# A change to a kernel

A Trainium2 kernel in raw Bass. Each change is traced through the code before it is run; then its result is given, and at the end why.

## The inputs

From the reference program:

~~~python
D_MODEL = 1024
BATCH = 1
SEQ = 256
DEPTH = 1
HEAD_DIM = 64
BLK = 128
NEG_INF = -1e30
SWA_WINDOW = 128
A_Q_HEADS = 4
A_KV_HEADS = 2
A_GROUP = A_Q_HEADS // A_KV_HEADS
A_COLS = (A_Q_HEADS + 2 * A_KV_HEADS) * HEAD_DIM
DILATED_PAIRS = ((128, 1), (512, 4), (2048, 16))
B_N_GROUPS = len(DILATED_PAIRS)
B_HEADS_PER_GROUP = 4
B_HEADS = B_N_GROUPS * B_HEADS_PER_GROUP
B_COLS = 3 * B_HEADS * HEAD_DIM
SEQ_ALIGN = BLK * max(d for _, d in DILATED_PAIRS)
C_HEADS = 8
C_NOPE = 64
C_ROPE = 32
C_V = 64
Q_LORA = 256
KV_LORA = 128
ROPE_THETA = 10000.0
C_COLS = Q_LORA + KV_LORA + C_ROPE
N_IN = A_COLS + B_COLS + C_COLS
D_MIX = A_Q_HEADS * HEAD_DIM + B_HEADS_PER_GROUP * HEAD_DIM + C_HEADS * C_V
N_BUCKETS = 32
MAX_DISTANCE = 2048
N_BIAS_HEADS = A_Q_HEADS + B_HEADS
N_GROUPS = 4
EXPERTS_PER_GROUP = 8
N_EXPERTS = N_GROUPS * EXPERTS_PER_GROUP
TOP_K = 2
D_EXPERT = 256
ROW_BLK = 256
DEEPNORM_ALPHA = (2 * DEPTH) ** 0.25
DEEPNORM_BETA = (8 * DEPTH) ** -0.25
def setup_inputs(seed=0):
    out = dict(first_inputs(seed))
    for name, value in second_inputs(seed + 1).items():
        if name != "x":
            out[name + "_2"] = value
    return out
def setup_inputs(seed=0):
    import zlib
    import numpy as np
    out = dict(_drawn_inputs(seed))
    spreads = {}
    factors = {'sinks': 7.357,
     'rel_bias': 2.99,
     'mla_q_norm': 4.641,
     'b_route_group': 4.45,
     'gqa_q_norm_2': 8.0,
     'gqa_k_norm_2': 8.0,
     'mem_norm_2': 8.0,
     'diff_lambda_2': 2.882,
     'diff_subln_2': 8.0,
     'b_route_expert': 2.982}
    for name, (base, spread) in spreads.items():
        noise = np.random.default_rng([zlib.crc32(name.encode()), seed]).standard_normal(out[name].shape)
        drawn = base * np.exp(spread * noise) if base else spread * noise
        out[name] = __import__('jax').numpy.asarray(drawn.astype(out[name].dtype))
    for name, factor in factors.items():
        out[name] = (out[name] * factor).astype(out[name].dtype)
    return out
~~~

## The kernel

This version passes the check below. Parts that the changes do not touch are left out, as marked.

~~~python
import math
from contextlib import ExitStack
import numpy as np
import concourse.bass as bass
from concourse import mybir
F32 = mybir.dt.float32
BF16 = mybir.dt.bfloat16
F32R = mybir.dt.float32r
I32 = mybir.dt.int32
ALU = mybir.AluOpType
ACT = mybir.ActivationFunctionType
X = mybir.AxisListType.X
P = 128
T = 256
D = 1024
KC = D // P
# ... lines 17 to 21 left out
HD = 64
# ... lines 23 to 29 left out
BIAS_HEADS = A_HEADS + B_HEADS * B_GROUPS
VALS = 3 * P - 1
GROUPS, PER_GROUP = 4, 8
EXPERTS = GROUPS * PER_GROUP
# ... lines 34 to 37 left out
PLACES = P // AT_ONCE
BUNCHES = EXPERTS // AT_ONCE
ROUNDS = T // PLACES
ABSENT = -1024.0
LAYERS = 2
D_HEADS, G_HEADS, M_HEADS = 6, 6, 4
TILES2 = 24
V_TILES = (6, 7, 8, 16)
GATE_TILES = (9, 10, 11, 17, 18, 19, 22, 23)
LAMBDA_INIT = [0.8 - 0.6 * math.exp(-0.3 * l) for l in range(LAYERS)]
_WIDTHS = [("ident", P), ("swap", P), ("headsum", P), ("before", P), ("cos_lin", T), ("sin_lin", T),
           ("cos_ax", T), ("sin_ax", T), ("causal", P), ("cos_c", 2 * HALF), ("sin_c", 2 * HALF),
           ("places", T), ("first32", EXPERTS), ("round_from", (ROUNDS - 1) * BUNCHES)]
CONST = {}
_at = 0
for _name, _w in _WIDTHS:
# ... lines 54 to 56 left out
def constants():
# ... lines 58 to 62 left out
    c["swap"] = (partner[:, None] == p[None, :]).astype(f)
# ... lines 64 to 70 left out
    c["cos_lin"], c["sin_lin"] = np.cos(lin), np.sin(lin) * sign
    place = np.where((p % HD < 32)[:, None], (t // 64)[None, :], (t % 64)[None, :]).astype(f)
    ax = (place * own).astype(f)
    c["cos_ax"], c["sin_ax"] = np.cos(ax), np.sin(ax) * sign
# ... lines 75 to 77 left out
    c["cos_c"], c["sin_c"] = np.cos(ang).reshape(P, -1), np.sin(ang).reshape(P, -1)
    c["places"] = np.broadcast_to(t[None, :], (P, T))
# ... lines 80 to 82 left out
    table = np.concatenate([np.asarray(c[n], f).reshape(P, -1) for n, _ in _WIDTHS], axis=1)
# ... lines 84 to 92 left out
    for g, dil in enumerate(DILATIONS):
# ... lines 94 to 101 left out
ITEMS += [f"bunch{b}_{k}" for b in range(BUNCHES) for k in range(3 * AT_ONCE)]
LOAD_ORDER2 = [0, 1, 2, 3, 4, 7, 8, 6, 9, 10, 5, 11]
for _l in range(LAYERS):
    ITEMS += [f"in{_l}_{n}" for n in LOAD_ORDER2] + [f"out{_l}_{s}" for s in range(4)]
ITEM = {name: n for n, name in enumerate(ITEMS)}
# ... lines 107 to 112 left out
PIECES = {f"bunch{b}_{k}": 2 for b in range(BUNCHES) for k in range(GATE_UP)}
def slot_of(n):
    if n < FIRST_EXPERT:
        return n % MIXERS_RING
    return EXPERT_SLOTS[(n - FIRST_EXPERT) % EXPERT_RING] if n < FIRST2 else (n - FIRST2) % MIXERS_RING
def bunch_item(b, j):
# ... lines 119 to 125 stand in the diff
    jobs = [("xt", k) for k in range(4)] + [("bias",), ("cnat", 0), ("cnat", 1), ("vec",)]
    jobs += [("tile1", n) for n in range(4)]
    jobs += [("ct",), ("tile1", 4), ("ckt",), ("avn",), ("cq", 0, 0), ("cq", 0, 1), ("cq", 1, 0), ("cq", 1, 1)]
    jobs += [("tile1", 5)] + [("ck", k) for k in range(4)] + [("cv", 0), ("cv", 1)]
    jobs += [("tile1", 10)] + [("cqt", k) for k in range(4)] + [("tile1", 11)]
    turns.append((jobs, None))
# ... lines 132 to 136 left out
    for n, s in enumerate(steps):
# ... lines 138 to 143 left out
    jobs = [("y1", s, tt) for s, tt in Y_ORDER]
    jobs += [("mv", 0, 0), ("mv", 0, 1)]
    jobs += [("x1t", k) for k in range(4)] + [("logit",), ("logitT",), ("mv", 1, 0), ("mv", 1, 1), ("rank",)]
    turns.append((jobs, None))
    turns.append(([], "experts"))
    for l in range(LAYERS):
        jobs = [("xt2", l, tt, half) for tt in range(2) for half in range(2)]
        for n in range(6):
            jobs.append(("tile2", l, n))
            if n >= 1:
                jobs.append(("swap", l, n - 1))
        turns.append((jobs, None))
# ... lines 156 to 158 left out
        before, behind = ([[] for _ in range(len(steps) + 2)] for _ in range(2))
        before[0].append(("swap", l, 5))
        for n, own in enumerate(tiles):
            for t in own:
                if 12 <= t <= 15:
                    behind[n + 1].append(("hsq", l, t))
                    before[n + 2].append(("swap", l, t))
                if t in V_TILES:
                    behind[n + 1].append(("vn", l, t))
        for n in range(3):
            behind[6 + 2 * n].append(("hso", l, n))
        for n, s in enumerate(steps):
            turns.append((before[n] + [("tile2", l, t) for t in tiles[n]] + behind[n], s))
        turns += [([], None), ([], None)]
# ... lines 173 to 179 stand in the diff
    return sum(BY_DVE[m] == BY_DVE[n] for m in range(n + 1))
STEPS = [s for _, s in TURNS if isinstance(s, tuple)]
STEP = {s: n for n, s in enumerate(STEPS)}
S_JOBS = {"A": 1, "B": 3, "C": 1, "D": 2, "G": 1, "M": 1}
T_JOBS = {"A": 1, "B": 3, "C": 1, "D": 1, "G": 1, "M": 1}
# ... lines 185 to 190 left out
def outputs_together():
    groups = []
    for n, (kind, l, h) in enumerate(STEPS):
# ... lines 194 to 199 left out
OUT_OF = {n: g for g, steps in enumerate(OUTS) for n in steps}
# ... lines 201 to 204 left out
LONG = ("tile1", "bv", "mk", "tile2")
S_OWNER = [n for n, s in enumerate(STEPS) for _ in range(S_JOBS[s[0]])]
def item_of(job):
    kind = job[0]
# ... lines 209 to 215 left out
    if kind == "y1":
        return [f"w_out{job[1]}"]
    if kind in ("mk", "mv"):
        return [f"mem_{kind[1]}{job[1]}"]
    if kind == "tile2":
        return [f"in{job[1]}_{job[2] // 2}"]
    if kind == "y2":
        return [f"out{job[1]}_{job[2]}"]
    return []
LAST_JOB = {}
for _n, _job in enumerate(JOBS):
# ... lines 227 to 230 left out
OF_TILES, OF_ITEMS = ("tile1", "tile2"), ("bv", "y1", "y2")
SPLITS = []
for _job in JOBS:
# ... lines 234 to 236 left out
SPLIT = {what: n for n, what in enumerate(SPLITS)}
UNIT_OWNER = [n for n, what in enumerate(SPLITS) for _ in range(1 if what[0] in OF_TILES else 2)]
def units_before(split):
    return UNIT_OWNER.index(split)
def users(split):
    what = SPLITS[split]
    return [JOB[what]] if what[0] in OF_TILES else [JOB[what + (tt,)] for tt in range(2)]
def freed_by(split):
    before = [UNIT_OWNER[u - UNITS] for u, owner in enumerate(UNIT_OWNER) if owner == split and u >= UNITS]
# ... lines 246 to 249 left out
OPENING = [SPLIT[("tile1", 0)]] + [SPLIT[("tile2", l, 0)] for l in range(LAYERS)]
# ... lines 251 to 253 left out
for _n in range(len(SPLITS)):
# ... lines 255 to 261 left out
    if SPLITS[_n] == ("y1", 2):
        _at = max(_at, JOB[("mk", 0, 0)])
# ... lines 264 to 270 left out
MIX_PARTS = [[(4, 8), (0, 3), (3, 4)]] + [[(0, 7), (7, 8)]] * LAYERS
# ... lines 272 to 275 left out
def build(nc, ins, out):
    ctx = ExitStack()
    with ctx:
        def sb(name, shape, dt=F32):
            return ctx.enter_context(nc.sbuf_tensor(name, shape, dt))
        def sem(name):
            return ctx.enter_context(nc.semaphore(name))
# ... lines 283 to 299 left out
        bias = sb("bias", [P, BIAS_HEADS * T])
# ... lines 301 to 308 left out
        router_w = sb("router_w", [P, KC * (GROUPS + EXPERTS)])
        router = router_w[:, :].rearrange("p (k n) -> p k n", k=KC)
# ... lines 311 to 314 left out
        def c_(name):
            a, b = CONST[name]
            return const[:, a:b]
        ident, swap, headsum, before = c_("ident"), c_("swap"), c_("headsum"), c_("before")
# ... lines 319 to 339 left out
        tile3 = tiles[:, :].rearrange("p (n t) -> p n t", n=TILES2)
# ... lines 341 to 343 left out
        bias3 = bias[:, :].rearrange("p (h t) -> p h t", h=BIAS_HEADS)
# ... lines 345 to 348 left out
        post_row = bias[:, 0:2048].rearrange("p (n d) -> p n d", n=2)
# ... lines 350 to 355 left out
        w_uq = bias[:, 1024:2560].rearrange("p (k n) -> p k n", k=2)
        w_ukv = bias[:, 2560:3584]
# ... lines 358 to 373 left out
        beyond_ring = {12: bias[:, 2048:4096], 13: probsT[:, :], 14: mixT[:, :], 15: xT[:, :], 16: k_c[:, :]}
# ... lines 375 to 396 left out
        sub_g = col(2)
        stats4 = ln_stats.rearrange("p (t c s) -> p t c s", t=2, c=2)
        mv3 = ln_mv.rearrange("p (t s) -> p t s", t=2)
        bucket_sb, rel_sb = probsT[0:N_BUCKETS, 0:VALS + 1], probsT[0:N_BUCKETS, 384:384 + BIAS_HEADS]
        unseen_sb, bias_sb = probsT[0:BIAS_HEADS, 512:512 + VALS], probsT[0:BIAS_HEADS, 1024:1024 + VALS]
# ... lines 402 to 407 stand in the diff
        def exp_tile(n):
            m = GATE_TILES.index(n)
            return k_c[:, T * m:T * m + T]
        rt = [0]
        def rcol(n):
# ... lines 413 to 421 left out
        chosen, gates, rank = rcol(64), rcol(64), rcol(64)
# ... lines 423 to 425 left out
        rank3 = rank.rearrange("p (t e) -> p t e", t=2)
# ... lines 427 to 431 left out
        loaded = [sem(f"loaded{s}") for s in range(EXPERT_RING)]
        x_in, const_in, vec_in, small_in = sem("x_in"), sem("const_in"), sem("vec_in"), sem("small_in")
        const_rest_in = sem("const_rest_in")
        ln1_in, ln2_in, post_in = sem("ln1_in"), sem("ln2_in"), sem("post_in")
        table_in, bias_out, bias_in, mem_in = sem("table_in"), sem("bias_out"), sem("bias_in"), sem("mem_in")
        bias_b_in = sem("bias_b_in")
        p_ready = sem("p_ready")
        p_act, p_dve = sem("p_act"), sem("p_dve")
        setup = sem("setup")
        c_sums, c_rstd, c_scaled = sem("c_sums"), sem("c_rstd"), sem("c_scaled")
        qc_roped, kc_roped = sem("qc_roped"), sem("kc_roped")
        scores, maxed, exped = sem("scores"), sem("maxed"), sem("exped")
        normed, turned, turned_out = sem("normed"), sem("turned"), sem("turned_out")
        o_ready, o_out = sem("o_ready"), sem("o_out")
        mem_sum, mem_scaled = sem("mem_sum"), sem("mem_scaled")
        ln_var, ln_rstd, ln_done = sem("ln_var"), sem("ln_rstd"), sem("ln_done")
        route_dif, route_exp, route_m, route_x = sem("route_dif"), sem("route_exp"), sem("route_m"), sem("route_x")
        chosen_done, routed = sem("chosen_done"), sem("routed")
        placed, gathered_ready, gathered_out = sem("placed"), sem("gathered_ready"), sem("gathered_out")
        back_ready, back_out = sem("back_ready"), sem("back_out")
        gu_half = sem("gu_half")
        gu_ready, gate_exped, hidden_done = sem("gu_ready"), sem("gate_exped"), sem("hidden_done")
        hT_ready, hT_out = sem("hT_ready"), sem("hT_out")
        y_ready, y0_out, y1_out, summed = sem("y_ready"), sem("y0_out"), sem("y1_out"), sem("summed")
        more_in, more_down_in, more_used = sem("more_in"), sem("more_down_in"), sem("more_used")
        moe_done = sem("moe_done")
        x_scaled = sem("x_scaled")
# ... lines 459 to 464 stand in the diff
        highs, lows = sem("highs"), sem("lows")
        x_highs, x_lows, mix_highs, mix_lows = sem("x_highs"), sem("x_lows"), sem("mix_highs"), sem("mix_lows")
# ... lines 467 to 474 stand in the diff
        def hsq_nth(l, n):
            order = [j[2] for j in JOBS if j[0] == "hsq" and j[1] == l]
            return l * len(order) + order.index(n) + 1
        block = ctx.enter_context(nc.Block())
        @block.sync
        def _(sp):
            def source(name):
# ... lines 482 to 492 left out
                if name[:2] == "b_":
                    at = A_COLS + 768 * "qkv".index(name[2]) + 256 * int(name[3])
# ... lines 495 to 498 left out
                if name[:4] == "mem_":
                    at = 256 * "kv".index(name[4])
# ... lines 501 to 515 left out
            def free_for_experts(n):
# ... lines 517 to 533 left out
                elif k == 15:
                    sp.wait_ge(p_ready, JOB[("logit",)] + 1)
                elif k == 16:
                    sp.wait_ge(p_ready, JOB[("mv", 1, 1)] + 1)
                else:
                    sp.wait_ge(p_ready, JOB[("y1", 3, 1)] + 1)
# ... lines 540 to 544 left out
            def load_expert(n):
# ... lines 546 to 549 left out
                if j < GATE_UP:
                    half = j // AT_ONCE
                    for m, name in enumerate(("w_expert_gate", "w_expert_up")):
# ... lines 553 to 560 left out
            for n in range(FIRST_EXPERT):
# ... lines 562 to 564 left out
                if n == 2:
                    sp.dma_start(const[:, P:N_CONST], ins["const_table"][:, P:N_CONST]).then_inc(const_rest_in, 16)
                    sp.wait_ge(p_dve, taken(JOB[("bias",)]))
# ... lines 568 to 609 left out
        def _(pool):
# ... lines 611 to 633 left out
            pool.wait_ge(p_ready, JOB[("cv", 1)] + 1)
            pool.dma_start(bias3[:, A_HEADS:BIAS_HEADS, :], shifted_rows(A_HEADS, BIAS_HEADS - A_HEADS)
                           ).then_inc(bias_b_in, 16)
            pool.wait_ge(p_ready, JOB[("mt", 3)] + 1)
            for n, name in enumerate(("ln1_g", "ln1_b")):
                pool.dma_start(ln_row[:, n, :], ins[name][0].partition_broadcast(P)).then_inc(ln1_in, 16)
            pool.wait_ge(ln_done, 2)
            for n, name in enumerate(("ln2_g", "ln2_b")):
                pool.dma_start(ln_row[:, n, :], ins[name][0].partition_broadcast(P)).then_inc(ln2_in, 16)
# ... lines 643 to 648 stand in the diff
                pe.wait_ge(loaded[slot_of(ITEM[name])], all_loaded(ITEM[name]))
            def product(dst, left, right, first, last):
                pe.matmul(dst, left[0], right[0], start=first, stop=False)
                pe.matmul(dst, left[0], right[1], start=False, stop=False)
                return pe.matmul(dst, left[1], right[0], start=False, stop=last)
# ... lines 654 to 662 left out
            def natural_product(dst, job, low, order, waits):
# ... lines 664 to 666 left out
                for k in order:
                    if k in waits:
                        pe.wait_ge(mix_lows, waits[k])
                    mm = product(dst[:, 0:COLS], (a_high3[:, k, own], low[:, k, own]), [a[:, k, :] for a in w],
                                 k == order[0], k == order[-1])
                return mm
            def output_product(dst, job, phase):
                order = [k for a, b in MIX_PARTS[phase] for k in range(a, b)]
                waits = {a: mix_part(phase, n) for n, (a, b) in enumerate(MIX_PARTS[phase])}
                return natural_product(dst, job, mix_low3, order, waits if job[-2:] == (0, 0) else {})
            def from_act(job):
                pe.wait_ge(p_act, taken(JOB[job]))
            def from_dve(job):
                pe.wait_ge(p_dve, taken(JOB[job]))
# ... lines 681 to 691 left out
            def run(job, j):
                kind = job[0]
                dst = bank(6 + j % 2)
                if j >= 2:
                    if BY_DVE[j - 2]:
                        pe.wait_ge(p_dve, taken(j - 2))
                    else:
                        pe.wait_ge(p_act, taken(j - 2))
# ... lines 700 to 710 left out
                elif kind == "bias":
# ... lines 712 to 714 left out
                elif kind == "cnat":
                    from_act(("xt", 3))
# ... lines 717 to 721 left out
                elif kind == "avn":
                    from_act(("tile1", 3))
                    for tt in range(2):
                        mm = pe.transpose(dst[:, P * tt:P * tt + P], tile3[:, 3, P * tt:P * tt + P], ident)
# ... lines 726 to 738 left out
                elif kind == "cq":
                    from_act(("ct",))
# ... lines 741 to 745 left out
                elif kind == "ck":
                    from_act(("ckt",))
# ... lines 748 to 752 left out
                elif kind == "cv":
                    from_act(("ckt",))
# ... lines 755 to 766 left out
                elif kind == "y1":
# ... lines 768 to 771 left out
                elif kind == "mk":
                    l, n = job[1:]
                    from_act(("mt", 3))
# ... lines 775 to 784 left out
                elif kind == "logit":
                    from_act(("x1t", 3))
# ... lines 787 to 790 left out
                elif kind == "logitT":
                    from_dve(("logit",))
# ... lines 793 to 796 left out
                elif kind == "rank":
# ... lines 798 to 804 left out
                elif kind == "xt2":
# ... lines 806 to 809 left out
                                       diagonal[:, P * tt:P * tt + P], start=True, stop=True)
                elif kind == "tile2":
                    mm = turned_product(dst, job, job[1] + 1)
                elif kind == "vn":
                    l, n = job[1:]
# ... lines 815 to 824 stand in the diff
                elif kind == "hso":
                    l, n = job[1:]
                    pe.wait_ge(o_squared, 3 * l + n + 1)
                    mm = pe.matmul(dst[:, 0:T], headsum, sq_tile(n), start=True, stop=True)
                elif kind == "y2":
# ... lines 830 to 839 left out
            def run_scores(step):
                kind, l, h = STEPS[step]
                n = s_first(step)
                if kind == "A":
                    for tile in (h % 2, 2):
                        from_act(("tile1", tile))
                    base = HD * (h // 2)
                    q, k = tile3[base:base + HD, h % 2, :], tile3[base:base + HD, 2, :]
# ... lines 848 to 850 left out
                elif kind == "C":
                    from_act(("cqt", 3))
# ... lines 853 to 860 left out
                elif kind == "B":
                    for g in range(B_GROUPS):
                        from_act(("tile1", 10 + 2 * g + 1))
                    base = HD * (h % 2)
                    def qk(g):
                        return (tile3[base:base + HD, 4 + 2 * g + h // 2, :],
                                tile3[base:base + HD, 10 + 2 * g + h // 2, :])
# ... lines 868 to 880 left out
                elif kind == "D":
                    pe.wait_ge(roped, max(rope_nth(l, h // 2), rope_nth(l, 3 + h // 2)))
                    banks = [s_bank(n), s_bank(n + 1)]
                    for tt in range(2):
                        for m in range(2):
                            base = HD * (h % 2) + 32 * m
                            q, k = tile3[base:base + 32, h // 2, :], tile3[base:base + 32, 3 + h // 2, :]
# ... lines 888 to 891 left out
                elif h % 2 == 0:
                    if kind == "G":
                        pe.wait_ge(k_copied, l + 1)
                    else:
                        from_act(("tile2", l, 20 + h // 2))
                    two = []
                    for m in range(2):
                        rows = slice(HD * m, HD * m + HD)
                        if kind == "G":
                            own = 15 if m == (h + m) // 3 else 16
                            two.append((s_bank(n + m), tile3[rows, 12 + h // 2, :], tile3[rows, own, :]))
                        else:
                            two.append((s_bank(n + m), tile3[rows, 20 + h // 2, :], mem_k[rows, l, h // 2, :]))
# ... lines 905 to 909 left out
            def run_turn(step):
# ... lines 911 to 913 left out
                for m in range(T_JOBS[kind]):
# ... lines 915 to 924 left out
                    for c, a in enumerate(at):
# ... lines 926 to 997 left out
            def gate_up(b):
                for half in range(2):
# ... lines 1000 to 1003 left out
                    for k in range(4 * half, 4 * half + 4):
                        for e, n in enumerate(items):
# ... lines 1006 to 1012 left out
            def down(b):
# ... lines 1014 to 1016 left out
                for half in range(2):
                    for k in range(2):
                        for e, n in enumerate(items):
# ... lines 1020 to 1024 left out
            def more_bunch(n):
# ... lines 1026 to 1029 left out
                for e in range(AT_ONCE):
                    pe.wait_ge(more_in, n * (32 * AT_ONCE) + 32 * (e + 1))
                    for m, w in enumerate((more_g, more_u)):
# ... lines 1033 to 1058 left out
            def experts():
                pe.wait_ge(p_act, taken(JOB[("mv", 1, 1)]))
                pe.wait_ge(p_dve, taken(JOB[("rank",)]))
# ... lines 1062 to 1098 left out
            out_due = None
            for jobs, what in TURNS:
                if what in STEP:
                    step = STEP[what]
                    run_scores(step)
# ... lines 1104 to 1109 stand in the diff
                        run_out(out_due)
                        out_due = None
                if out_due is not None:
                    run_out(out_due)
                    out_due = None
# ... lines 1115 to 1119 left out
                elif jobs == []:
# ... lines 1121 to 1128 left out
        def _(act):
            chain = [0]
            def link(ins_):
                chain[0] += 1
                ins_.then_inc(act_chain, 1)
                act.wait_ge(act_chain, chain[0])
# ... lines 1135 to 1138 left out
            def take(job, j):
# ... lines 1140 to 1150 left out
                elif kind == "tile1":
                    n = job[1]
                    q = n < 2 or 4 <= n < 10
                    op = act.activation(tile3[:, n, :], src[:, 0:T], ACT.Copy, scale=(HD ** -0.5 if q else 1.0))
# ... lines 1155 to 1194 left out
                elif kind == "tile2":
                    l, n = job[1:]
                    if 12 <= n <= 15:
                        act.activation(sq_tile(n), src[:, 0:T], ACT.Square).then_inc(squared, 1)
                        at = (37 if n < 15 else 39) + l
                        op = act.activation(tile3[:, n, :], src[:, 0:T], ACT.Copy, scale=vecs[:, at:at + 1])
                    elif n in GATE_TILES:
                        act.activation(exp_tile(n), src[:, 0:T], ACT.Exp, scale=-1.0)
                        op = act.activation(tile3[:, n, :], src[:, 0:T], ACT.Copy)
                    else:
                        op = act.activation(tile3[:, n, :], src[:, 0:T], ACT.Copy)
                elif kind == "vn":
                    l, n = job[1:]
                    op = act.activation(v2[:, :, V_TILES.index(n), :], src[:, 0:256].rearrange("p (t n) -> p t n", t=2),
# ... lines 1209 to 1218 left out
                op.then_inc(p_act, 1)
            def gate_sigmoid(l, n):
                e = exp_tile(n)
                act.wait_ge(p_act, taken(JOB[("tile2", l, n)]))
                link(act.activation(e, e, ACT.Ln, bias=1.0))
                act.activation(e, e, ACT.Exp, scale=-1.0).then_inc(sigmoid, 1)
            def exps(step):
# ... lines 1226 to 1255 left out
                else:
                    s = bank(b0 % 3)
                    for tt in range(2):
                        op = act.activation(pr[:, T * tt:T * tt + T], s[:, T * tt:T * tt + T], ACT.Exp,
                                            bias=n_[:, tt:tt + 1], scale=HD ** -0.5, accum_out=s_[:, tt:tt + 1])
# ... lines 1261 to 1278 left out
            def inverse_root(dst, src, scale=1.0, bias=0.0):
                link(act.activation(dst, src, ACT.Ln, scale=scale, bias=bias))
                return act.activation(dst, dst, ACT.Exp, scale=-0.5)
            def layer_stats(n, tt):
                act.wait_ge(ln_var, 2 * n + tt + 1)
                inverse_root(ln_rs[:, tt:tt + 1], mv3[:, tt, 1:2], bias=eps5).then_inc(ln_rstd, 1)
# ... lines 1285 to 1299 left out
            def x_high(phase, part):
                if phase == 0:
                    act.wait_ge(p_act, taken(JOB[("xt", 3)]))
                else:
                    act.wait_ge(p_dve, taken(JOB[("xt2", phase - 1, part // 2, part % 2)]))
                own = X_PARTS[phase][part]
                act.activation(a_high3[own], (xT3 if phase else xT_1)[own], ACT.Copy).then_inc(x_highs, 1)
            def mix_high(phase, part):
                if part == 0:
                    act.wait_ge(p_ready, max(users(SPLIT[("y1", 0) if phase == 0 else ("y2", phase - 1, 0)] - 1)) + 1)
# ... lines 1310 to 1368 left out
            for jobs, what in TURNS:
                if what in STEP:
                    step = STEP[what]
                    exps(step)
                    out_due = due_out(step) if STEPS[step - 2][0] == "D" else None
                    if what == ("C", 0, 0):
                        memory()
                    if what == ("B", 0, 2):
# ... lines 1377 to 1382 stand in the diff
                        for tt in range(2):
                            start_layer(0, tt)
                    if job == ("xt2", 1, 0, 0):
                        start_layer(1, 1)
                    if job[0] == "xt2":
# ... lines 1388 to 1391 left out
                    if not BY_DVE[j]:
# ... lines 1393 to 1402 left out
                        if job == ("tile2", 0, 3):
                            act.wait_ge(lam_sum, 1)
                            act.activation(lam_e, lam_s, ACT.Exp).then_inc(lam_exp, 1)
                    elif job[:2] == ("y1", 3):
                        layer_stats(0, job[2])
                    elif job[0] == "logitT":
# ... lines 1409 to 1412 left out
                    if job[0] == "tile2" and job[2] in GATE_TILES:
# ... lines 1414 to 1423 left out
                elif what is not None:
# ... lines 1425 to 1429 left out
                    if what[0] in "DG" and STEP[what] - STEP[("D", what[1], 0)] in (4, 6, 8):
                        n = (STEP[what] - STEP[("D", what[1], 0)]) // 2 - 2
                        act.wait_ge(o_out, OUT_OF[STEP[("D", what[1], 2 * n)]] + 1)
                        act.activation(sq_tile(n), mix3[:, n, :], ACT.Square).then_inc(o_squared, 1)
                elif jobs == []:
# ... lines 1435 to 1446 left out
        def _(dve):
            chain = [0]
            def link(ins_):
                chain[0] += 1
                ins_.then_inc(dve_chain, 1)
                dve.wait_ge(dve_chain, chain[0])
            def rope4(dst1, dst2, cos, sin, t, last=None):
                t1, t2, t3, t4 = t
                dve.tensor_tensor(t1, dst1, cos, ALU.mult)
                dve.tensor_tensor(t2, dst2, sin, ALU.mult)
                dve.tensor_tensor(t3, dst1, sin, ALU.mult)
                link(dve.tensor_tensor(t4, dst2, cos, ALU.mult))
                link(dve.tensor_tensor(dst1, t1, t2, ALU.subtract))
                return dve.tensor_tensor(dst2, t3, t4, ALU.add)
# ... lines 1461 to 1468 left out
            def rms(dst, src, n, junk, eps):
                link(dve.tensor_tensor_reduce(out=junk, in0=src, in1=src, scale=1.0, scalar=0.0,
                                              op0=ALU.mult, op1=ALU.add, accum_out=dst))
                return dve.tensor_scalar(dst, dst, 1.0 / n, eps, ALU.mult, ALU.add)
            def lambda_sums():
# ... lines 1474 to 1477 left out
                for l in range(LAYERS):
                    op = dve.tensor_reduce(lam_s[:, 2 * l:2 * l + 2], lp[:, l, :, 0, :], X, ALU.add)
                op.then_inc(lam_sum, 1)
            def latent_sums():
                dve.wait_ge(p_act, taken(JOB[("cnat", 1)]))
# ... lines 1483 to 1489 left out
            def latent_norm():
# ... lines 1491 to 1502 left out
                rope4(c_nat[:, :, a:a + HALF], c_nat[:, :, a + HALF:a + 2 * HALF],
                      c_("cos_c").rearrange("p (t n) -> p t n", t=2), c_("sin_c").rearrange("p (t n) -> p t n", t=2),
                      t).then_inc(kc_roped, 1)
            def latent_rope():
                dve.wait_ge(p_act, taken(JOB[("cq", 1, 1)]))
                for tt in range(2):
                    q = qc_nat[:, tt, :].rearrange("p (h n) -> p h n", h=C_HEADS)
                    a, b = (c_(n)[:, HALF * tt:HALF * tt + HALF].unsqueeze(1).to_broadcast([P, C_HEADS, HALF])
# ... lines 1511 to 1516 left out
            def take(job, j):
# ... lines 1518 to 1520 left out
                if kind == "bias":
                    dve.wait_ge(table_in, 48)
                    dve.tensor_tensor(bias_sb, src[0:BIAS_HEADS, 0:VALS], unseen_sb, ALU.add).then_inc(p_dve, 1)
                elif kind == "y1":
                    s, tt = job[1:]
                    xs = x2[:, tt, 256 * s:256 * s + 256]
                    dve.scalar_tensor_tensor(xs, xs, ALPHA, src[:, 0:256], ALU.mult, ALU.add).then_inc(p_dve, 1)
                elif kind == "logit":
                    n = GROUPS + EXPERTS
                    dve.tensor_scalar(logitT_sb[0:n, :], src[0:n, 0:T], route_b[0:n, :], None, ALU.add
                                      ).then_inc(p_dve, 1)
                elif kind == "logitT":
                    dve.tensor_copy(lg, src[:, 0:72].rearrange("p (t n) -> p t n", t=2)).then_inc(p_dve, 1)
                elif kind == "xt2":
                    l, tt, half = job[1:]
                    g = vecs[:, 8 * l + 4 * half:8 * l + 4 * half + 4].unsqueeze(2).to_broadcast([P, 4, P])
                    dve.tensor_tensor(xT3[:, 4 * half:4 * half + 4, P * tt:P * tt + P],
                                      src.rearrange("p (c t) -> p c t", c=4), g, ALU.mult).then_inc(p_dve, 1)
                elif kind == "rank":
                    e = EXPERTS
                    link(dve.tensor_tensor(rank, src[:, 0:2 * e], chosen, ALU.mult))
                    link(dve.tensor_scalar(e_sc, chosen, -ABSENT, ABSENT, ALU.mult, ALU.add))
# ... lines 1543 to 1567 stand in the diff
                link(dve.tensor_copy(tile3[0:HD, 16, :], tile3[HD:P, 15, :]))
                dve.tensor_copy(tile3[HD:P, 16, :], tile3[0:HD, 15, :]).then_inc(k_copied, 1)
            def maxes(step):
                kind, l, h = STEPS[step]
                par = step % 2
                m_, n_ = mx[:, 8 * par:8 * par + 8], nm[:, 4 * par:4 * par + 4]
# ... lines 1574 to 1577 left out
                def biased(dst, s, b, m):
                    return dve.tensor_tensor_reduce(out=dst, in0=s, in1=b, scale=1.0, scalar=LOW, op0=ALU.add,
# ... lines 1580 to 1619 left out
            def norms(step):
# ... lines 1621 to 1626 left out
                if kind == "A":
                    link(dve.tensor_tensor(s_[:, 0:2], s_[:, 0:2], sink_e[:, 2 * par:2 * par + 2], ALU.add))
                link(dve.reciprocal(s_[:, 0:w], s_[:, 0:w]))
                if kind == "D":
# ... lines 1631 to 1635 left out
                    for tt in range(2):
                        op = dve.scalar_tensor_tensor(pr[:, T * tt:T * tt + T], pr[:, 512 + T * tt:512 + T * tt + T],
                                                      s_[:, 2 + tt:3 + tt], pr[:, T * tt:T * tt + T],
                                                      ALU.mult, ALU.add)
# ... lines 1640 to 1644 left out
            def outs(group):
# ... lines 1646 to 1650 left out
                if kind in "GM":
# ... lines 1652 to 1655 left out
                    dve.tensor_tensor(mix3[rows, chunk, :], src, tile3[rows, n, :], ALU.mult).then_inc(o_out, 1)
# ... lines 1657 to 1675 left out
            def first_of(one, score, best, values3, n):
                def wide(a):
                    return a.unsqueeze(2).to_broadcast([P, 2, n])
                order = c_("first32")[:, EXPERTS - n:EXPERTS].unsqueeze(1).to_broadcast([P, 2, n])
# ... lines 1680 to 1685 left out
            def route():
                dve.memset(ones, 1.0)
                dve.wait_ge(p_dve, taken(JOB[("logitT",)]))
# ... lines 1689 to 1706 left out
                dve.tensor_tensor(chosen, e_one1, e_one2, ALU.add).then_inc(chosen_done, 1)
# ... lines 1708 to 1720 left out
            def more_rounds():
                dve.wait_ge(p_dve, taken(JOB[("rank",)]))
# ... lines 1723 to 1740 left out
            def places(g, r, then):
# ... lines 1742 to 1781 left out
            def experts():
# ... lines 1783 to 1786 left out
                for b in range(BUNCHES):
# ... lines 1788 to 1790 left out
                    if b + 2 < BUNCHES:
                        places(b + 2, None, link)
# ... lines 1793 to 1801 left out
                for n in AT_EXPERTS:
                    low(n)
# ... lines 1804 to 1815 left out
            def low(n):
                dve.wait_ge(highs, n + 1)
                w_h, w_l = split_like_raw(n)
                dve.tensor_tensor(w_l, raw_of(n), as_f32(w_h), ALU.subtract).then_inc(lows, 1)
# ... lines 1820 to 1829 left out
            def silu(l, n):
                dve.wait_ge(sigmoid, silu_nth(l, n))
                tl = tile3[:, n, :]
                dve.tensor_tensor(tl, tl, exp_tile(n), ALU.mult).then_inc(gate_silu, 1)
                if n in GATE_TILES[1:3]:
                    gate(l, GATE_TILES.index(n))
            def sub_norm(l, n):
                dve.wait_ge(p_act, taken(JOB[("hso", l, n)]))
                dve.scalar_tensor_tensor(mix3[:, n, :], mix3[:, n, :], sub_g[:, l:l + 1], sq_tile(n),
# ... lines 1839 to 1841 left out
            def gate(l, c):
                dve.wait_ge(gate_silu, silu_nth(l, GATE_TILES[c]))
                dve.wait_ge(sub_done, 3 * l + c + 1)
                dve.tensor_tensor(mix3[:, c, :], mix3[:, c, :], tile3[:, GATE_TILES[c], :], ALU.mult
                                  ).then_inc(gated, 1)
            def gained(l, m, tt):
                if (m, tt) == (0, 0):
                    dve.wait_ge(post_in, 32)
                dve.wait_ge(p_act, taken(JOB[("y2", l, m, tt)]))
                own = slice(COLS * m, COLS * m + COLS)
                return dve.tensor_tensor(y_nat[:, tt, own], y_nat[:, tt, own], post_row[:, l, own], ALU.mult)
            def end_layer(l, tt):
                dve.wait_ge(p_act, taken(JOB[("y2", l, 3, tt)]))
                dve.tensor_reduce(y_ms[:, tt:tt + 1], y_sq[:, 4 * tt:4 * tt + 4], X, ALU.add).then_inc(y_sum, 1)
                link(gained(l, 3, tt))
                dve.wait_ge(y_rstd, 2 * l + tt + 1)
                dve.scalar_tensor_tensor(x2[:, tt, :], y_nat[:, tt, :], y_rs[:, tt:tt + 1], x2[:, tt, :],
                                         ALU.mult, ALU.add).then_inc(x_done, 1)
            j = step = drained = 0
            subs_due, gates_due, lows_due, lows_now = [], [], [], []
            out_due = None
            for jobs, what in TURNS:
                if what in STEP:
# ... lines 1865 to 1877 left out
                    subs_due, gates_due, lows_now, lows_due = [], [], lows_due, []
                    if not jobs or jobs[0][0] != "swap":
                        for n in lows_now:
                            low(n)
                        lows_now = []
                    if what == ("B", 0, 3):
                        mix_low_part(0, 0)
                    if what[0] == "D" and what[2] == 4:
# ... lines 1886 to 1891 stand in the diff
                        dve.wait_ge(const_rest_in, 16)
                        dve.tensor_copy(causal_b[:, :], c_("causal")).then_inc(setup, 1)
                    if what is None:
                        for n in lows_due:
                            low(n)
# ... lines 1897 to 1906 left out
                    if job[0] == "xt2" and job[3] == 1:
# ... lines 1908 to 1915 left out
                    if job[:2] == ("y1", 3):
                        dve.wait_ge(p_dve, taken(j))
# ... lines 1918 to 1920 left out
                    if job == ("logitT",):
                        route()
                    if job[0] == "tile2" and job[2] in GATE_TILES:
                        gates_due.append(job[1:])
                    if job == ("tile2", 0, 3):
# ... lines 1926 to 1928 left out
                        for l in range(LAYERS):
                            dve.tensor_scalar(neg_lam[:, l:l + 1], neg_lam[:, l:l + 1], -LAMBDA_INIT[l], None, ALU.add)
# ... lines 1931 to 1940 left out
                    for n in lows_now:
                        low(n)
                    lows_now = []
# ... lines 1944 to 1951 left out
                elif what is None and jobs == []:
# ... lines 1953 to 1983 left out
~~~

## The check

Each version is built for the chip and then run in the instruction-level simulator with its race detector on. The run must end, and the outputs must be finite and agree with the reference within bounds. A version can fail by a data race, a semaphore race, a deadlock, NaN or inf, wrong values, a read of memory that it has not written, or a refusal by the build. The simulator fills memory that was never written with NaN and refuses most reads of bytes that still belong to an earlier tile.

## Change 1, to the kernel above

~~~diff
--- before.py
+++ after.py
@@ -119,7 +119,7 @@
     return FIRST_EXPERT + PER_BUNCH * b + j
 def all_loaded(n):
     return 16 * sum(PIECES.get(ITEMS[m], 1) for m in range(n + 1) if slot_of(m) == slot_of(n))
-TAKEN_BY_DVE = ("bias", "xt2", "y1", "logit", "logitT", "rank", "swap")
+TAKEN_BY_DVE = ("bias", "xt2", "y1", "logit", "logitT", "rank")
 Y_ORDER = ((0, 0), (0, 1), (1, 0), (1, 1), (2, 0), (3, 0), (2, 1), (3, 1))
 def schedule():
     turns = []
@@ -173,7 +173,8 @@
         turns.append(([("y2", l, s, tt) for s, tt in Y_ORDER], None))
     return turns
 TURNS = schedule()
-JOBS = [job for jobs, _ in TURNS for job in jobs]
+JOBS = [job for jobs, _ in TURNS for job in jobs if job[0] != "swap"]
+ROPES = [job[1:] for jobs, _ in TURNS for job in jobs if job[0] == "swap"]
 JOB = {job: n for n, job in enumerate(JOBS)}
 BY_DVE = [job[0] in TAKEN_BY_DVE for job in JOBS]
 def taken(n):
@@ -402,6 +403,7 @@
         rope_s = q_c[:, 0:512]
         mem_junk = q_c[:, 0:D]
         rope_a = q_c[:, 7 * T:8 * T]
+        partners = [router_w[:, 0:T], c_("places")]
         def sq_tile(n):
             m = n - 12 if n >= 12 else 4 + n
             return q_c[:, T * m:T * m + T]
@@ -459,6 +461,7 @@
         y_sum, y_rstd, x_done = sem("y_sum"), sem("y_rstd"), sem("x_done")
         lam_sum, lam_exp = sem("lam_sum"), sem("lam_exp")
         sigmoid = sem("sigmoid")
+        swapped = sem("swapped")
         roped, squared, gate_silu, gated = sem("roped"), sem("squared"), sem("gate_silu"), sem("gated")
         o_squared, sub_done, k_copied = sem("o_squared"), sem("sub_done"), sem("k_copied")
         router_in, latent_in = sem("router_in"), sem("latent_in")
@@ -467,8 +470,7 @@
         act_chain, dve_chain, moe_chain = sem("act_chain"), sem("dve_chain"), sem("moe_chain")
         stored = sem("stored")
         def rope_nth(l, n):
-            order = [j[2] for j in JOBS if j[0] == "swap" and j[1] == l]
-            return l * len(order) + order.index(n) + 1
+            return ROPES.index((l, n)) + 1
         def silu_nth(l, n):
             order = [j[2] for j in JOBS if j[0] == "tile2" and j[1] == l and j[2] in GATE_TILES]
             return l * len(order) + order.index(n) + 1
@@ -643,6 +645,14 @@
             for n in range(LAYERS):
                 pool.dma_start(post_row[:, n, :], ins["post_norm_2"][n].partition_broadcast(P)
                                ).then_inc(post_in, 16)
+            for n, (l, t) in enumerate(ROPES):
+                pool.wait_ge(p_act, taken(JOB[("tile2", l, t)]))
+                if n >= 2:
+                    pool.wait_ge(roped, n - 1)
+                for m in range(P // 32):
+                    for half in range(2):
+                        a, b = 32 * m + 16 * half, 32 * m + 16 * (1 - half)
+                        pool.dma_start(partners[n % 2][a:a + 16, :], tile3[b:b + 16, t, :]).then_inc(swapped, 16)
         @block.tensor
         def _(pe):
             def arrived(name):
@@ -815,10 +825,6 @@
                     from_act(("tile2", l, n))
                     for tt in range(2):
                         mm = pe.transpose(dst[:, P * tt:P * tt + P], tile3[:, n, P * tt:P * tt + P], ident)
-                elif kind == "swap":
-                    l, n = job[1:]
-                    from_act(("tile2", l, n))
-                    mm = pe.matmul(dst[:, 0:T], swap, tile3[:, n, :], start=True, stop=True)
                 elif kind == "hsq":
                     pe.wait_ge(squared, hsq_nth(*job[1:]))
                     mm = pe.matmul(dst[:, 0:T], headsum, sq_tile(job[2]), start=True, stop=True)
@@ -1104,6 +1110,8 @@
                     out_due = due_out(step)
                     drained = 0
                 for job in jobs:
+                    if job[0] == "swap":
+                        continue
                     run(job, j)
                     j += 1
                     if out_due is not None and job[0] in LONG:
@@ -1377,6 +1385,8 @@
                         mix_high(0, 0)
                     drained = 0
                 for job in jobs:
+                    if job[0] == "swap":
+                        continue
                     for n in SPLIT_AT.get(j, ()):
                         high(n)
                     if job == ("xt2", 0, 0, 0):
@@ -1543,25 +1553,21 @@
                     link(dve.tensor_tensor(rank, rank, e_sc, ALU.add))
                     dve.tensor_reduce(cnt_b, src[:, 2 * e:3 * e].rearrange("p (b e) -> p b e", b=BUNCHES), X, ALU.max
                                       ).then_inc(p_dve, 1)
-                elif kind == "swap":
-                    l, n = job[1:]
-                    cos, sin = (("cos_lin", "sin_lin") if n < 6 else ("cos_ax", "sin_ax"))
-                    tl = tile3[:, n, :]
-                    if n >= 12:
-                        dve.wait_ge(p_act, taken(JOB[("hsq", l, n)]))
-                    else:
-                        dve.wait_ge(p_act, taken(JOB[("tile2", l, n)]))
-                    if rope_nth(l, n) > 1:
-                        dve.wait_ge(roped, rope_nth(l, n) - 1)
-                    link(dve.tensor_tensor(rope_a, src[:, 0:T], c_(sin), ALU.mult))
-                    op = dve.tensor_tensor(tl, tl, c_(cos), ALU.mult)
-                    op.then_inc(p_dve, 1)
-                    dve.wait_ge(p_dve, taken(j))
-                    op = dve.tensor_tensor(tl, tl, rope_a, ALU.add)
-                    if n >= 12:
-                        link(op)
-                        op = dve.tensor_tensor(tl, tl, sq_tile(n), ALU.mult)
-                    op.then_inc(roped, 1)
+            def rope(l, n):
+                cos, sin = (("cos_lin", "sin_lin") if n < 6 else ("cos_ax", "sin_ax"))
+                tl = tile3[:, n, :]
+                m = rope_nth(l, n)
+                if m > 1:
+                    dve.wait_ge(roped, m - 1)
+                dve.wait_ge(swapped, 128 * m)
+                dve.tensor_tensor(rope_a, partners[(m - 1) % 2], c_(sin), ALU.mult)
+                link(dve.tensor_tensor(tl, tl, c_(cos), ALU.mult))
+                op = dve.tensor_tensor(tl, tl, rope_a, ALU.add)
+                if n >= 12:
+                    dve.wait_ge(p_act, taken(JOB[("hsq", l, n)]))
+                    link(op)
+                    op = dve.tensor_tensor(tl, tl, sq_tile(n), ALU.mult)
+                op.then_inc(roped, 1)
             def exchange(l):
                 dve.wait_ge(roped, rope_nth(l, 15))
                 dve.wait_ge(p_act, taken(JOB[("vn", l, 16)]))
@@ -1886,6 +1892,12 @@
                         exchange(what[1])
                     drained = 0
                 for job in jobs:
+                    if job[0] == "swap":
+                        rope(*job[1:])
+                        for n in lows_now:
+                            low(n)
+                        lows_now = []
+                        continue
                     if job == ("cnat", 0):
                         for half in range(2):
                             x_low_part(0, half)
~~~

### Trace

1. The hunks in order.
 - `TAKEN_BY_DVE` loses "swap".
 - `JOBS` drops the swap jobs. `ROPES` lists them as `(l, t)` in turn order.
 - `partners` is a pair of [128, 256] fp32 views, `router_w[:, 0:T]` and `c_("places")`.
 - A new semaphore `swapped` is created.
 - `rope_nth` becomes the position in `ROPES` plus one.
 - The Pool queue gets a loop over `ROPES`, with eight DMAs per rope from `tile3` into `partners[n % 2]`, each adding 16 to `swapped`.
 - PE loses the swap matmul, and the PE and ACT job loops skip swap entries.
 - DVE's swap branch becomes `rope(l, n)`, which waits on `swapped` and reads `partners`. The DVE loop calls it and flushes `lows_now`.

2. Job numbering. All engines count `j` only for jobs in `JOBS`, because each loop continues on "swap" before `j` moves. Banks `6 + j % 2` therefore stay consistent on PE, ACT and DVE, and `BY_DVE[j - 2]` is indexed over the same list. No other printed line looks up `JOB[("swap", ...)]`. This closes.

3. Rope numbers. Each layer first emits swaps 0 to 4, then 5, then tiles 12 to 15 in turn order. That gives 10 ropes per layer and 20 in all. The old form was `l * len(order) + order.index(n) + 1`, and the new index agrees because layer 0's entries all come first. The last wait is `128 * 20 = 2560`, and the Pool loop makes 20 × 8 × 16 = 2560. The totals match.

4. Does the copy give the permutation that the matmul gave? The line that builds `partner` is left out. Of the printed lines, D uses 32-row pieces, `tile3[base:base + 32, ...]`, and the axial table switches at `p % HD < 32`. Exchanging the two 16-row halves of every 32 rows is consistent with both. For m = 0, half = 0: a = 0, b = 16. For half = 1: a = 16, b = 0. For m = 3, the rows are 96 to 127. All 128 destination rows are written once. Nothing printed contradicts the mapping.

5. Space and legality of the operands. `router_w` has 8 × 36 = 288 columns, so 0:256 fits. `places` is T = 256 wide. The DMAs move fp32 to fp32 between SBUF rows, with partitions taken from dim 0. `tensor_tensor(rope_a, partners, c_(sin))` has SBUF inputs starting at partition 0. These are legal.

6. Are the borrowed buffers still needed? `router_w` feeds the "logit" job, which precedes the experts. `places` is the table by which expert rows are placed; the exact lines are left out. The first Pool copy waits for `p_act` of `("tile2", 0, 0)`. That product consumes `xT3`, made by DVE from "xt2" after the expert turn. The printed chain therefore puts the first write after both uses, and no later use of either name is printed.

7. DVE inside `rope`. `rope_a` is written by the first product, and the second is linked, so the wait covers both only if completion on DVE is in order. `rope4` uses the same shape, linking only its fourth product, and the `link` wait sits before the add. For n >= 12 the `p_act` wait for "hsq" stands before the wait that `link` emits, and `link(op)` attaches its increment to the already issued add. The overwrite of `tl` comes after `swapped`, which is meant to say that the copies have read it. That depends on step 9.

8. Can the queues block each other? Pool's rope n (0-based) waits `roped >= n - 1` for n >= 2, and DVE's rope m (1-based) waits `swapped >= 128 * m`. For m = 3 (n = 2), Pool needs `roped >= 1`, which rope 1 supplies. ROPES order follows turn order, so `tile2` of each entry is taken no later than its swap turn. The wait before the `post_norm_2` DMAs is left out. No cycle appears in the printed lines.

9. What does `dve.wait_ge(swapped, 128 * m)` prove? Rope 1 has n = 0, l = 0, t = 0. Its eight DMAs write `partners[0]`. For n = 1 Pool executes only `pool.wait_ge(p_act, taken(JOB[("tile2", 0, 1)]))`; the `roped` wait starts at `if n >= 2`. Pool then issues eight more DMAs, to `partners[1]`, on the same `swapped`. Nothing there waits for the first eight to land.

10. By hand for rope 1: the wait is for 128. Seven of the first group's DMAs give 112. One DMA of the second group gives 128 while the eighth copy, rows 112 to 127 of `partners[0]`, may still be in flight. Partial counts from several engines can do the same. The DVE product then reads `partners[0]` before its last rows are in, and `tl` is overwritten while a copy may still read it.

11. Could queue order close this? All sixteen DMAs are issued from Pool. The Trainium skill's DMA page says two DMAs through the same engine are not ordered in their writes, and that nothing orders DMAs across the 16 engines. It also says that when two DMAs in flight share one semaphore, a wait for the earlier one's count can pass early, and asks for one semaphore per slot in flight. So issue order does not close it.

12. Does `tile2` timing close it? DVE's rope 1 comes after "tile2 0 1" in the turn (`if n >= 1: swap n - 1`), and Pool issues group 2 upon that same ACT evacuation. The overlap is thus the normal case. A middle trip, n = 5: Pool waits `roped >= 4`, which means groups 0 to 3 were counted, while group 4 may be in flight when group 5 starts. DVE waits 640 for rope 5, and group 5 can contribute. The last trip, n = 19: `roped >= 18` leaves group 18 open beside group 19. The final wait, 2560, needs every increment.

13. Do other shared semaphores of the kernel have the same form? `ln1_in` and `post_in` are waited on or sized for all their DMAs, such as `dve.wait_ge(post_in, 32)`. `loaded` is one per slot. `more_in` is waited on in steps, but its issuing lines are left out. None of these orders `swapped`.

14. Weighing. The numbering, permutation shape, space and progress hold as far as printed. The unclosed point is the single `swapped` semaphore for two buffers in flight, present from the first rope on every schedule that the code allows. The race detector should object that a wait for 128 × m can be met by the next rope's increments. A data race on `partners` is the consequence of the same fault, and wrong values would come only after it. The forecast is a semaphore race. The remaining doubt is whether the detector accepts one queue's DMAs as completing in order.

Verdict before the run: it fails with a semaphore race (chance of passing: 20 in 100).

### Result

The version failed with a semaphore race.

~~~text
SemaphoreRace: DVE (I-7614) waits for semaphore $184 swapped >= 128, which can be met by Pool (I-582) (incremented it to 16), Pool (I-583) (incremented it to 32), Pool (I-584) (incremented it to 48), Pool (I-585) (incremented it to 64), Pool (I-586) (incremented it to 80), Pool (I-587) (incremented it to 96), Pool (I-588) (incremented it to 112), Pool (I-589) (incremented it to 128) and also by Pool (I-587) (incremented it to 96), Pool (I-588) (incremented it to 112), Pool (I-589) (incremented it to 128), Pool (I-591) (incremented it to 144), Pool (I-592) (incremented it to 160), Pool (I-593) (incremented it to 176), Pool (I-594) (incremented it to 192), Pool (I-595) (incremented it to 208): on hardware the wait may pass after either.
~~~

## Trying a fix

Steps 9 and 10 found this fault. DVE's wait for `swapped >= 128` counts Pool's first eight copies, I-582 to I-589, but I-591 to I-595 of the second rope can fill it instead. Each of the two buffers needs its own semaphore, with the trip number as its count.

~~~diff
--- before.py
+++ after.py
@@ -462,5 +462,5 @@
         lam_sum, lam_exp = sem("lam_sum"), sem("lam_exp")
         sigmoid = sem("sigmoid")
-        swapped = sem("swapped")
+        swapped = [sem(f"swapped{n}") for n in range(2)]
         roped, squared, gate_silu, gated = sem("roped"), sem("squared"), sem("gate_silu"), sem("gated")
         o_squared, sub_done, k_copied = sem("o_squared"), sem("sub_done"), sem("k_copied")
@@ -653,5 +653,6 @@
                     for half in range(2):
                         a, b = 32 * m + 16 * half, 32 * m + 16 * (1 - half)
-                        pool.dma_start(partners[n % 2][a:a + 16, :], tile3[b:b + 16, t, :]).then_inc(swapped, 16)
+                        pool.dma_start(partners[n % 2][a:a + 16, :], tile3[b:b + 16, t, :]
+                                       ).then_inc(swapped[n % 2], 16)
         @block.tensor
         def _(pe):
@@ -1560,5 +1561,5 @@
                 if m > 1:
                     dve.wait_ge(roped, m - 1)
-                dve.wait_ge(swapped, 128 * m)
+                dve.wait_ge(swapped[(m - 1) % 2], 128 * ((m + 1) // 2))
                 dve.tensor_tensor(rope_a, partners[(m - 1) % 2], c_(sin), ALU.mult)
                 link(dve.tensor_tensor(tl, tl, c_(cos), ALU.mult))
~~~

Copy group n adds to `swapped[n % 2]`. Group n + 2, the next on that semaphore, is issued only after `roped >= n + 1`, so after the wait for group n. Twenty ropes give ten groups and 1280 per semaphore, which the last waits match. One more semaphore should fit. The remaining risk is a fault that the first one hid: another reader of the borrowed buffers, or an ordering in left-out lines that rested on the old swap jobs. Chance of passing: 80 in 100.

The patched version passed the check.

The pass confirms that one semaphore per buffer is enough for the check, and that no second fault stood behind the first there; the patched version was not run on a chip. The patch cures the fault. It keeps the copies, the two buffers and the overlap of two groups, and costs one more semaphore. The three edits were tested together. No other printed line needs mending.

## Why change 1 failed

The Trainium skill's DMA page gives the rule: two DMAs in flight that share one semaphore can fill each other's count. By that page the result on a chip could be harmed: stale partner rows, or `tl` overwritten while a copy still reads it. Not run on a chip. Before the change one PE matmul per rope made the partner rows, so no DMA increments were mixed.

The trace in hindsight. Steps 9 and 11 decided it, and they hold. Step 10 is right that the counts can mix, but the message does not print its set of seven and one: it prints three of the first group with five of the second. By the DMA page each copy from Pool adds one from each of 16 engines, so on a chip the mix would come from the partial counts that step 10 names last.

Step 12 is false where it says that `roped >= 4` "means groups 0 to 3 were counted": rope 4's wait for 512 has the same fault, since group 4 needs only `roped >= 3` and can fill in for group 3. The same holds for `roped >= 18` and group 17.

Step 13 goes beyond the printed code where it says "`ln1_in` and `post_in` are waited on or sized for all their DMAs": the printed `post_in` wait is 32 for two DMAs, but no printed line waits on `ln1_in`.

Step 8 is false where it says that the wait before the `post_norm_2` DMAs is left out: the Pool lines in front of them are printed without a gap, and the last wait there is `pool.wait_ge(ln_done, 2)`.

Steps 4, 6 and 8 rested partly on left-out lines. The patched version keeps the row mapping, the borrowed buffers and the `roped` wait, and its pass bears out in the check what the three steps conclude. The message of the failed run settles step 14's doubt: the detector does not take one queue's DMAs as completing in order.

To carry over. When a change lets a second batch of DMAs start before the first is awaited, check whether both add to one semaphore: a threshold equal to the first batch's total can then be met by a mix of the two.
